# A change to a kernel

A Trainium2 kernel in Tile for eight cores. Each change is traced through the code before it is run; then its result is given, and at the end why.

## The inputs

From the reference program:

~~~python
D_MODEL = 2048
BATCH = 1
SEQ = 1024
DEPTH = 1
GRID_W = 64
CTX_LEN = 256
Q_BLOCK = 128
HEAD_DIM = 128
BRANCH_W = 512
N_BRANCHES = 4
MIX_W = N_BRANCHES * BRANCH_W
A_HEADS = 4
A_KV_HEADS = 2
B_HEADS = 4
NA_KH = 8
NA_KW = 16
C_HEADS = 4
C_KV_HEADS = 2
WINDOW = 128
D_HEADS = 4
MLA_KV_RANK = 512
MLA_NOPE = 128
MLA_ROPE = 64
MLA_V = 128
MLA_QK = MLA_NOPE + MLA_ROPE
ROPE_THETA = 10000.0
EPS = 1e-6
IN_SPLITS = (
    A_HEADS * HEAD_DIM, A_KV_HEADS * HEAD_DIM, A_KV_HEADS * HEAD_DIM, BRANCH_W,
    B_HEADS * HEAD_DIM, B_HEADS * HEAD_DIM, B_HEADS * HEAD_DIM, BRANCH_W,
    C_HEADS * HEAD_DIM, C_KV_HEADS * HEAD_DIM, C_KV_HEADS * HEAD_DIM, BRANCH_W,
    D_HEADS * MLA_QK, MLA_KV_RANK, MLA_ROPE, BRANCH_W,
)
IN_COLS = sum(IN_SPLITS)
kernel_name = 'hybrid_parallel_heads_flow_block'
_drawn_inputs = setup_float32
def setup_float32(seed: int = 0) -> dict:
    key = jax.random.key(0)
    ks = jax.random.split(key, 22)
    f32 = jnp.float32
    def normal(k, shape, scale=1.0):
        return scale * jax.random.normal(k, shape, f32)
    def gain(k, shape):
        return 1.0 + 0.05 * jax.random.normal(k, shape, f32)
    D = D_MODEL
    return {
        'x': normal(ks[0], (BATCH, SEQ, D)),
        'c': normal(ks[1], (BATCH, D)),
        'ctx': normal(ks[2], (BATCH, CTX_LEN, D)),
        'c_ctx': normal(ks[3], (D,)),
        'norm_g': gain(ks[4], (DEPTH, D)),
        'w_ada': normal(ks[5], (DEPTH, D, 3 * D), 0.5 * D ** -0.5),
        'b_ada': normal(ks[6], (DEPTH, 3 * D), 0.01),
        'w_in': normal(ks[7], (DEPTH, D, IN_COLS), D ** -0.5),
        'w_out': normal(ks[8], (DEPTH, MIX_W, D), MIX_W ** -0.5),
        'a_q_g': gain(ks[9], (DEPTH, HEAD_DIM)),
        'a_k_g': gain(ks[10], (DEPTH, HEAD_DIM)),
        'b_q_g': gain(ks[11], (DEPTH, HEAD_DIM)),
        'b_k_g': gain(ks[12], (DEPTH, HEAD_DIM)),
        'b_rpb': normal(ks[13], (DEPTH, B_HEADS, 2 * NA_KH - 1, 2 * NA_KW - 1), 0.1),
        'c_q_g': gain(ks[14], (DEPTH, HEAD_DIM)),
        'c_k_g': gain(ks[15], (DEPTH, HEAD_DIM)),
        'c_sink': normal(ks[16], (DEPTH, C_HEADS), 0.5),
        'd_q_g': gain(ks[17], (DEPTH, MLA_QK)),
        'd_k_g': gain(ks[18], (DEPTH, MLA_QK)),
        'd_kv_g': gain(ks[19], (DEPTH, MLA_KV_RANK)),
        'd_w_uk': normal(ks[20], (DEPTH, MLA_KV_RANK, D_HEADS * MLA_NOPE), MLA_KV_RANK ** -0.5),
        'd_w_uv': normal(ks[21], (DEPTH, MLA_KV_RANK, D_HEADS * MLA_V), MLA_KV_RANK ** -0.5),
    }
def setup_float32(seed=0):
    import zlib
    import numpy as np
    out = dict(_drawn_inputs(seed))
    spreads = {}
    factors = {'ctx': 5.967,
     'norm_g': 8.0,
     'b_ada': 8.0,
     'a_q_g': 8.0,
     'a_k_g': 8.0,
     'b_q_g': 8.0,
     'b_k_g': 8.0,
     'b_rpb': 8.0,
     'c_q_g': 8.0,
     'c_k_g': 8.0,
     'c_sink': 8.0,
     'd_q_g': 8.0,
     'd_k_g': 8.0,
     'd_kv_g': 8.0,
     'd_w_uk': 8.0}
    for name, (base, spread) in spreads.items():
        noise = np.random.default_rng([zlib.crc32(name.encode()), seed]).standard_normal(out[name].shape)
        drawn = base * np.exp(spread * noise) if base else spread * noise
        out[name] = __import__('jax').numpy.asarray(drawn.astype(out[name].dtype))
    for name, factor in factors.items():
        out[name] = (out[name] * factor).astype(out[name].dtype)
    return out
def setup_inputs():
    return {k: jnp.asarray(v).astype(jnp.bfloat16) for k, v in setup_float32(0).items()}
~~~

## The kernel

This version passes the check below. Parts that the changes do not touch are left out, as marked.

~~~python
import ml_dtypes
import numpy as np
from concourse import bass, mybir
from concourse.libnrt import PhysicalAddress, get_dma_mask_from_physical, logical_to_physical_core_id
BF = mybir.dt.bfloat16
FP = mybir.dt.float16
F32 = mybir.dt.float32
ACTF = mybir.ActivationFunctionType
ALU = mybir.AluOpType
AX = mybir.AxisListType
ds = bass.ds
EPS = 1e-6
# ... lines 13 to 55 left out
def kernel(tc, ins, outs):
    nc = tc.nc
    out = outs[0]
    V, S, T, G = nc.vector, nc.scalar, nc.tensor, nc.gpsimd
    ET = mybir.EngineType
    pid = nc.partition_id()
    u = pid % 2
    h = pid // 2
    hp = (pid // 2) % 2
    j = pid // 4
    rope_np, mb_np, mc_np = _tables()
    rope_d = nc.inline_tensor(rope_np.reshape(8, 128, 384).astype(np.float16), name="rope_tab")
# ... lines 68 to 77 left out
    w_ada = ins["w_ada"][0]
    w_out = ins["w_out"][0]
    kp = lambda ap: ap.rearrange("(k p) c -> p k c", p=128)
    def stt(eng, out, in0, scalar, in1, op0, op1, **kw):
        return eng.scalar_tensor_tensor(out, in0, scalar, in1, op0, op1, **kw)
    def bc(ap, n):
        return ap.unsqueeze(1).broadcast_to([128, n, ap.shape[-1]])
    P = tc.sbuf_pool(name="main", bufs=1)
    with P as P:
        def sb(shape, dt, name):
            return P.tile(shape, dt, name=name)
        mod = sb([128, 8, 8], F32, "mod")
# ... lines 90 to 99 left out
        rd_ = sb([128, 10, 580], mybir.dt.uint16, "rd")
        rd = rd_[:].bitcast(FP)
# ... lines 102 to 113 left out
        W1 = P.tile([128, 16, 512], BF, name="W1", tag="wb")
# ... lines 115 to 118 left out
        RP = right.__enter__()
        W3 = RP.tile([128, 16, 512], BF, name="W3", tag="wa3")
        hT = RP.tile([128, 16, 640], FP, name="hT")
# ... lines 122 to 125 left out
        W4 = rt([128, 16, 576], BF, "W4", "wa4")
        W2 = rt([128, 16, 320], BF, "W2")
        hS = rt([128, 16, 256], FP, "hS")
        hD = rt([128, 16, 128], FP, "hD")
        uk = rt([128, 4, 256], BF, "uk")
        grow = rt([128, 1666], BF, "grow")
        gq = rt([128, 576], F32, "gq")
        rq = rt([128, 4, 384], FP, "rq")
        rk = rt([128, 2, 256], FP, "rk")
        rr = rt([128, 128], FP, "rr")
# ... lines 136 to 147 left out
        ) as cc, tc.manual_schedule(engines=engines):
            s_mod, s_ac, s_b, s_d, s_g = cc.sems[:5]
            def send_arms(make, after=None, cc=cc):
                for arm in tc.SwitchCoreId([ET.Pool], n=512):
# ... lines 152 to 154 left out
                    for (dst_rank, src, dst, sem) in make(rank):
# ... lines 156 to 159 left out
                        cc.remote_dma(dst, src, remote_sem=sem, pid=pa.pnc, routing_id=pa.rid, dma_engine_mask=mask)
# ... lines 161 to 163 left out
            def bulk(out, in_, after=None):
                d = nc.sync.dma_start(out=out, in_=in_)
                prev = [after] if after is not None else []
                if len(queue) >= 3:
                    prev.append(queue[-3])
                for p in prev:
                    tc.add_manual_dep(d.ins, p.ins.name, mybir.DependencyInfo(mybir.DependencyClass.Sync, mybir.DependencyReason.DATA),
                                      reason="few loads in flight, so that exchanges pass")
                queue.append(d)
            def load_w(dst, off_expr, n, c2):
                bulk(out=dst[:, c2 * 8:(c2 + 1) * 8, :], in_=kp(w_in[c2 * 1024:(c2 + 1) * 1024, ds(off_expr, n)]))
            def load_w4(q, after=None):
                bulk(after=after, out=W4[:, q * 4:(q + 1) * 4, :], in_=kp(w_in[q * 512:(q + 1) * 512, 5888:6464]))
            st_pool = tc.sbuf_pool(name="start", bufs=1)
            with st_pool as SP, tc.psum_pool(name="ps_start", bufs=1) as PS:
                crow = SP.tile([32, 128], BF, name="crow")
                wa = SP.tile([128, 16, 2, 256], BF, name="wa")
# ... lines 181 to 189 left out
                nc.sync.dma_start(out=crow[16:32, :], in_=ins["c_ctx"].rearrange("(a b) -> a b", b=128))
                nc.sync.dma_start(out=identb[:], in_=id_bf[:, :])
                load_w4(0)
                nc.scalar.dma_start(out=identf[:], in_=id_fp[:, :])
                def load_x(t):
                    bulk(out=xb[t][:], in_=ins["x"][0, ds(u * ((7 - 2 * t) * 128) + t * 128, 128), :])
                bada = ins["b_ada"][0].rearrange("(a b) -> a b", b=128)
                nc.scalar.dma_start(out=crow2[0:2, :], in_=ins["norm_g"][0].rearrange("(a b) -> a b", b=128)[ds(pid * 2, 2), :])
                for s3 in range(3):
# ... lines 199 to 212 stand in the diff
                    if name == "c_sink":
                        nc.gpsimd.dma_start(out=row[:, 1152:1153], in_=ins[name][0:1, ds(h, 1)])
                        pos += 2
# ... lines 216 to 224 stand in the diff
                th = SP.tile([128, 32], F32, name="th")
                S.activation(th[:], ct[:, 0:32], ACTF.Tanh, scale=0.5)
                S.activation(warm[:], epst[:], ACTF.Sqrt)
                th2 = SP.tile([128, 32], F32, name="th2")
                stt(V, th2[:], th[:], 1.0, ct[:, 0:32], ALU.add, ALU.mult)
                V.tensor_scalar(scT[:].rearrange("p a b -> p (a b)"), th2[:], 0.5, None, ALU.mult)
                pc2 = PS.tile([128, 1024], BF, name="pc", tag="tr", bufs=3)
                T.transpose(pc2[:, 0:8], crow2[:], identb[0:8, 0:8])
# ... lines 233 to 238 left out
                def stats(t):
                    xn = SP.tile([128, 2048], FP, name="xn", bufs=3)
                    xns[t] = xn
                    S.activation(xn[:], xb[t][:], ACTF.Square, scale=2048.0 ** -0.5, accum_out=ssx[:, t:t + 1])
                    rsqrt(rsx[:, t:t + 1], ssx[:, t:t + 1])
                    V.tensor_scalar(xn[:], xb[t][:], rsx[:, t:t + 1], None, ALU.mult)
                def transp(t):
                    xn = xns[t]
                    for hf in range(2):
                        pt = PS.tile([128, 8, 128], FP, name="pt", tag="tr", bufs=3)
                        for k8 in range(8):
                            k = hf * 8 + k8
                            T.transpose(pt[:, k8, :], xn[:, k * 128:(k + 1) * 128], identf[:])
                        V.tensor_copy(hT[:, hf * 8:(hf + 1) * 8, t * 128:(t + 1) * 128], pt[:])
                pa = [PS.tile([128, 2], F32, name=f"pa{i}") for i in range(4)]
                def ada(c4):
                    for k in range(c4 * 4, c4 * 4 + 4):
                        for i in range(4):
                            sec, kk = i // 2, i % 2
                            T.matmul(pa[i][:], wa[:, k, sec, kk * 128:(kk + 1) * 128], scT[:, :, k],
                                     start=(k == 0), stop=(k == 15))
                def gains(which):
                    for c0, c1 in which:
                        pg = PS.tile([128, 512], F32, name="pg", tag="tr", bufs=3)
                        T.matmul(pg[:, 0:c1 - c0], orow[:], row[:, c0:c1], start=True, stop=True)
                        if c0 == 0:
                            V.tensor_scalar(gq[:, 0:384], pg[:, 0:384], 128.0 ** -0.5, None, ALU.mult)
                            V.tensor_scalar(gq[:, 384:512], pg[:, 384:512], 192.0 ** -0.5, None, ALU.mult)
                        elif c0 == 512:
                            V.tensor_scalar(gq[:, 512:576], pg[:, 0:64], 192.0 ** -0.5, None, ALU.mult)
                            V.tensor_copy(grow[:, 576:960], pg[:, 64:448])
                        elif c0 == 960:
                            V.tensor_copy(grow[:, 960:1152], pg[:, 0:192])
                            V.tensor_copy(snk[:], pg[:, 192:193])
                        else:
                            V.tensor_copy(grow[:, c0:c1], pg[:, 0:c1 - c0])
# ... lines 275 to 297 stand in the diff
                for c2 in range(2):
                    load_w(W2[:, :, 0:192], h * 192 + 5120, 192, c2)
                    load_w(W2[:, :, 192:320], h * 128 + 2560, 128, c2)
                cc.remote_dma_broadcast_einops(mod[:], sm[:], remote_sem=s_mod, repeat="R p f -> S p R f")
                cc.wait_inc(s_mod, 16, acquire=[mod[:]])
                for i in range(2):
                    o = i * 128
                    G.tensor_tensor(t1k[:, :, o:o + 128], rk[:, :, 0:128], bc(gk[:, o:o + 128], 2), ALU.mult)
                    G.tensor_tensor(t2k[:, :, o:o + 64], rk[:, :, 128:192], bc(gk[:, o + 64:o + 128], 2), ALU.mult)
                    G.tensor_tensor(t2k[:, :, o + 64:o + 128], rk[:, :, 192:256], bc(gk[:, o:o + 64], 2), ALU.mult)
# ... lines 308 to 314 stand in the diff
                    G.tensor_tensor(t1q[:, :, o:o + 128], rq[:, :, 0:128], bc(gq[:, o:o + 128], 4), ALU.mult)
                    G.tensor_tensor(t2q[:, :, o:o + 64], rq[:, :, 128:192], bc(gq[:, o + 64:o + 128], 4), ALU.mult)
                    G.tensor_tensor(t2q[:, :, o + 64:o + 128], rq[:, :, 192:256], bc(gq[:, o:o + 64], 4), ALU.mult)
                G.tensor_copy(t1q[:, :, 256:512], bc(gq[:, 256:512], 4))
# ... lines 319 to 345 stand in the diff
            flip = rt([128, 128], BF, "flip")
            tall = rt([128, 1152], BF, "tall")
            tall2 = rt([128, 1152], BF, "tall2")
            nc.sync.dma_start(out=mct[:].rearrange("p a b -> p (a b)"), in_=mc_d[ds(u, 1), :, :].rearrange("a p f -> (a p) f"))
            nc.sync.dma_start(out=mbt[:].rearrange("p a b -> p (a b)"), in_=mb_d[ds(u, 1), :, :].rearrange("a p f -> (a p) f"))
            Wg = RP.tile([128, 16, 512], BF, name="Wg", tag="wa3")
            for c2 in range(2):
                for i, off in enumerate((1024, 4608, 6464, 3072)):
                    load_w(Wg[:, :, i * 128:(i + 1) * 128], h * 128 + off, 128, c2)
# ... lines 355 to 360 left out
            sg = sb([128, 4, 512], BF, "sg")
# ... lines 362 to 366 left out
            for t in range(4):
                nc.sync.dma_start(out=xr[:, t, :], in_=ins["x"][0, ds(u * ((7 - 2 * t) * 128) + t * 128, 128), ds(h * 512, 512)])
            with tc.sbuf_pool(name="work", bufs=2) as WK, tc.psum_pool(name="ps_proj", bufs=1) as PS:
                def acc():
# ... lines 371 to 384 stand in the diff
                    sq = WK.tile([128, 512], F32, name="sq")
                    S.activation(sq[:, 0:n * 128], ps[:, 0:n * 128], ACTF.Square, scale=128.0 ** -0.5)
                    V.tensor_reduce(ss[:, 0:n], sq[:, 0:n * 128].rearrange("p (a b) -> p a b", b=128), AX.X, ALU.add)
                def rstd_of(ss, n):
# ... lines 389 to 395 left out
                def rope_heads(outap, n, t2, nh, hd):
# ... lines 397 to 401 left out
                    V.tensor_tensor(v3[:, :, 0:half], n3[:, :, half:hd], t3[:, :, 0:half], ALU.mult)
                    V.tensor_tensor(v3[:, :, half:hd], n3[:, :, 0:half], t3[:, :, half:hd], ALU.mult)
                    V.tensor_tensor(outap, outap, v[:, 0:nh * hd], ALU.add)
                stages = []
                def lat(i):
                    st = {}
                    def mm():
# ... lines 409 to 416 stand in the diff
                        sq = WK.tile([128, 512], F32, name="sq")
                        ss = small()
                        S.activation(sq[:], ps[:], ACTF.Square, scale=512.0 ** -0.5, accum_out=ss[:, 0:1])
                        r = rstd_of(ss[:, 0:1], 1)
                        n = WK.tile([128, 512], FP, name="n")
                        stt(V, n[:], ps[:], r[:, 0:1], gkv, ALU.mult, ALU.mult)
                        st["n"] = n
                        sq2 = WK.tile([128, 64], F32, name="sq2")
# ... lines 425 to 434 left out
                    def tr():
# ... lines 436 to 439 left out
                        if i == 0:
                            def mk_d(r):
                                res = []
                                for x in range(8):
# ... lines 444 to 446 left out
                                    else:
                                        res.append((d, sd_[:, 0, :], rd_[:, r + 2, :], s_d))
                                return res
                            send_arms(mk_d)
                            cc.wait_inc(s_d, 96, acquire=[rd_[:]])
                    return mm, vec, tr
                def kv(i):
                    st = {}
# ... lines 455 to 461 stand in the diff
                        sumsq(ps, 2, ss)
                        r = rstd_of(ss[:, 0:2], 2)
                        n = WK.tile([128, 512], FP, name="n")
                        scale_heads(n, ps, r, 2)
                        kk_ = WK.tile([128, 256], FP, name="kk_")
                        if i == 0:
                            V.tensor_tensor(kk_[:], n[:, 0:256], gk[:, 0:256], ALU.mult)
                        else:
                            V.tensor_tensor(kk_[:], n[:, 0:256], t1k[:, i - 1, :], ALU.mult)
                            rope_heads(kk_[:], n[:, 0:256], t2k[:, i - 1, :], 2, 128)
                        S.copy(sac[:, :, i, 128:256].bitcast(BF), ps[:, 256:512].rearrange("p (a b) -> p a b", b=128))
                        st["kk"] = kk_
                    def tr():
                        tp = trp()
                        for b in range(2):
                            T.transpose(tp[:, b * 128:(b + 1) * 128], st["kk"][:, b * 128:(b + 1) * 128], identf[:])
                        V.tensor_copy(sac[:, :, i, 0:128], tp[:, 0:256].rearrange("p (a b) -> p a b", b=128))
                        if i == 2:
                            send_arms(mk_ac)
                            cc.wait_inc(s_ac, 128, acquire=[ra[:], rc[:]])
                    return mm, vec, tr
                def mk_ac(r):
# ... lines 484 to 486 left out
                    for d in order:
# ... lines 488 to 491 left out
                        if d % 2 == us:
                            if hps == 0:
                                res.append((d, sac[:, 1, :, :], rc[:, 0:3, :], s_ac))
                            else:
                                res.append((d, sac[:, 1, 1:3, :], rc[:, 3:5, :], s_ac))
                        elif hps == 0:
                            res.append((d, sac[:, 1, 0, :], rc[:, 5, :], s_ac))
                        else:
                            res.append((d, sac[:, 1, 2, :], rc[:, 6, :], s_ac))
                    return res
                def q1(t):
# ... lines 503 to 509 stand in the diff
                        sumsq(ps, 4, ss)
                        r = rstd_of(ss[:, 0:4], 4)
                        n = WK.tile([128, 384], FP, name="nq")
                        scale_heads(n, ps, r, 3)
                        kb = WK.tile([128, 128], FP, name="kb")
                        stt(V, kb[:], ps[:, 384:512], r[:, 3:4], gk[:, 256:384], ALU.mult, ALU.mult)
                        qq = WK.tile([128, 384], FP, name="qq")
                        V.tensor_tensor(qq[:], n[:], t1q[:, t, 0:384], ALU.mult)
                        rope_heads(qq[:, 0:256], n[:, 0:256], t2q[:, t, 0:256], 2, 128)
                        st["qq"], st["kb"] = qq, kb
                    def tr():
                        tp = trp()
                        for b in range(3):
                            T.transpose(tp[:, b * 128:(b + 1) * 128], st["qq"][:, b * 128:(b + 1) * 128], identf[:])
                        T.transpose(tp[:, 384:512], st["kb"][:], identf[:])
                        V.tensor_copy(qT[:, 0:3, t * 128:(t + 1) * 128], tp[:, 0:384].rearrange("p (a b) -> p a b", b=128))
                        S.copy(sbb[:, t, 0:128], tp[:, 384:512])
                    return mm, vec, tr
                def q2(t):
# ... lines 529 to 535 stand in the diff
                        sq3 = WK.tile([128, 192], F32, name="sq3")
                        S.activation(sq3[:], p2[:, 0:192], ACTF.Square, scale=192.0 ** -0.5, accum_out=ss[:, 0:1])
                        r = rstd_of(ss[:, 0:1], 1)
                        n = WK.tile([128, 192], FP, name="nd")
                        S.mul(n[:], p2[:, 0:192], r[:, 0:1])
                        S.copy(sbb[:, t, 128:256].bitcast(BF), p2[:, 192:320])
                        qq = WK.tile([128, 192], FP, name="qd")
                        V.tensor_tensor(qq[:], n[:], t1q[:, t, 384:576], ALU.mult)
                        rope_heads(qq[:, 128:192], n[:, 128:192], t2q[:, t, 256:320], 1, 64)
                        st["qq"] = qq
                    def tr():
                        tp = trp()
                        T.transpose(tp[:, 0:128], st["qq"][:, 0:128], identf[:])
                        T.transpose(tp[0:64, 128:256], st["qq"][:, 128:192], identf[:])
                        V.tensor_copy(qT[:, 3, t * 128:(t + 1) * 128], tp[:, 0:128])
                        S.copy(qTr[:, t * 128:(t + 1) * 128], tp[0:64, 128:256])
                    return mm, vec, tr
                def bctx():
# ... lines 554 to 561 stand in the diff
                        sumsq(pb, 1, ss)
                        r = rstd_of(ss[:, 0:1], 1)
                        kb = WK.tile([128, 128], FP, name="kb")
                        stt(V, kb[:], pb[:, 0:128], r[:, 0:1], gk[:, 256:384], ALU.mult, ALU.mult)
                        S.copy(sbb[:, 4, 128:256].bitcast(BF), pb[:, 128:256])
                        st["kb"] = kb
                    def tr():
                        tp = trp()
                        T.transpose(tp[:, 0:128], st["kb"][:], identf[:])
                        V.tensor_copy(sbb[:, 4, 0:128], tp[:, 0:128])
                        send_arms(lambda r: [(r ^ 1, sbb[:, 2:5, :], rb[:], s_b)])
                        cc.wait_inc(s_b, 16, acquire=[rb[:]])
                    return mm, vec, tr
                def bias_loads():
                    def mm():
                        V.memset(spad[:], 0.0)
                        nc.gpsimd.dma_start(out=spad[2:17, 48:79], in_=ins["b_rpb"][0, ds(h, 1), :, :].rearrange("a r c -> (a r) c"))
                        nc.gpsimd.dma_start(out=flip[:], in_=flip_d[:, :])
                        nc.gpsimd.dma_start(out=scratch[:, :], in_=spad[:])
                        for qr in range(2):
                            src = bass.AP(tensor=scratch, offset=(1 - qr) * 128, ap=[[1, 64], [128, 18], [1, 64]])
                            nc.gpsimd.dma_start(out=tall[qr * 64:(qr + 1) * 64, :].rearrange("p (a b) -> p a b", b=64), in_=src)
                    return mm, (lambda: None), (lambda: None)
                def gate_ada():
                    st = {}
                    def mm():
                        pg = acc()
                        for i in range(2):
                            for k in range(16):
                                T.matmul(pg[:, i:i + 1], wag[:, k, i * 128:(i + 1) * 128], scT[:, 0, k:k + 1],
                                         start=(k == 0), stop=(k == 15))
                        st["pg"] = pg
                    def vec():
                        V.tensor_tensor(gown[:], st["pg"][:, 0:2], ct[:, 38:40], ALU.add)
                        send_arms(lambda r: [(r, gown[:], gall[:, r % 2, :], s_g), (r ^ 1, gown[:], gall[:, r % 2, :], s_g)])
                        cc.wait_inc(s_g, 32, acquire=[gall[:]])
                    return mm, vec, lambda: None
                def dkv(i):
                    st = {}
                    def mm():
# ... lines 602 to 609 stand in the diff
                        ss = small()
                        sq3 = WK.tile([128, 192], F32, name="sq3")
                        for q in range(2):
                            S.activation(sq3[:, 0:128], ps[:, q * 256:q * 256 + 128], ACTF.Square, scale=192.0 ** -0.5,
                                         accum_out=ss[:, q:q + 1])
                        ss2 = small("ss2")
                        V.tensor_tensor(ss2[:, 0:2].unsqueeze(2), ss[:, 0:2].unsqueeze(2),
                                        rd[:, 2 * i:2 * i + 2, 576:578].bitcast(F32), ALU.add)
                        r = rstd_of(ss2[:, 0:2], 2)
                        st["kx"] = []
                        for q in range(2):
                            kx = WK.tile([128, 192], FP, name="kx", bufs=4)
                            stt(V, kx[:, 0:128], ps[:, q * 256:q * 256 + 128], r[:, q:q + 1], gkd[:, 0:128], ALU.mult, ALU.mult)
                            V.tensor_scalar(kx[:, 128:192], rd[:, 2 * i + q, 512:576], r[:, q:q + 1], None, ALU.mult)
                            st["kx"].append(kx)
                        S.copy(vd[:, 2 * i:2 * i + 2, :], ps[:].rearrange("p (a b) -> p a b", b=256)[:, :, 128:256])
                    def tr():
                        tp = trp()
                        for q in range(2):
                            T.transpose(tp[:, q * 128:(q + 1) * 128], st["kx"][q][:, 0:128], identf[:])
                            T.transpose(tp[0:64, 256 + q * 128:384 + q * 128], st["kx"][q][:, 128:192], identf[:])
                        V.tensor_copy(kd[:, 2 * i:2 * i + 2, :], tp[:, 0:256].rearrange("p (a b) -> p a b", b=128))
                        S.copy(kdr[:, 2 * i:2 * i + 2, :], tp[0:64, 256:512].rearrange("p (a b) -> p a b", b=128))
                    return mm, vec, tr
                def mask_b():
                    def vec():
                        for c3 in range(3):
                            pt = acc()
                            T.matmul(pt[:, 0:384], flip[:], tall[:, c3 * 384:(c3 + 1) * 384], start=True, stop=True)
                            V.tensor_copy(tall2[:, c3 * 384:(c3 + 1) * 384], pt[:, 0:384])
                        for dl in range(-2, 4):
                            off = (8 + 2 * dl) * 64 - u * (4 * dl * 64) if dl >= 0 else (8 + 2 * dl) * 64 + u * (-4 * dl * 64)
                            V.tensor_copy(t2b[:, dl + 2, :], tall2[:, ds(off, 128)])
                        for i, (jq, kt) in enumerate(B_PAIRS):
                            V.tensor_tensor(mbt[:, i, :], mbt[:, i, :], t2b[:, kt - jq + 2, :], ALU.add)
                    return (lambda: None), vec, (lambda: None)
                def gate_rows():
                    def mm():
                        dg = WK.tile([128, 4, 128], FP, name="dg", bufs=1)
                        for i in range(4):
                            V.tensor_scalar(dg[:, i, :], identf[:], gall[:, i // 2, i % 2:i % 2 + 1], None, ALU.mult)
                        ps = acc()
# ... lines 652 to 671 stand in the diff
        for q in range(4):
            nc.sync.dma_start(out=wo[:, q * 4:(q + 1) * 4, :], in_=kp(w_out[q * 512:(q + 1) * 512, ds(h * 512, 512)]))
        late = tc.sbuf_pool(name="late", bufs=1, side="right", reuse_waits="tile")
        LP = late.__enter__()
        ro = LP.tile([128, 4, 4, 4, 128], BF, name="ro")
        rf = LP.tile([128, 2, 4, 4, 512], BF, name="rf")
        with tc.collective(replica_groups=[list(range(8))], shared_outs=[ro[:], rf[:]], sems=9) as cc2, \
                tc.manual_schedule(engines=engines):
            s_o = cc2.sems[0:5]
            s_f = cc2.sems[5:9]
            with tc.sbuf_pool(name="attn", bufs=2) as AT, tc.psum_pool(name="ps_attn", bufs=1) as PS:
# ... lines 683 to 689 left out
                class Unit:
# ... lines 691 to 713 left out
                    def scores(self):
# ... lines 715 to 719 left out
                        if self.slot in (0, 2):
                            for c0 in range(0, 10, 4):
                                c1 = min(c0 + 4, 10)
# ... lines 723 to 728 left out
                        else:
                            for c0 in range(0, self.nt, 4):
                                c1 = min(c0 + 4, self.nt)
# ... lines 732 to 771 left out
                    def values(self):
                        if self.slot == 0:
                            tiles_of[self.jq] = (bank("pv", "pv"), AT.tile([128, 512], FP, name="o16"), AT.tile([128, 4, 128], BF, name="ot"))
                        pv, o16, _ = tiles_of[self.jq]
# ... lines 776 to 779 left out
                def gate(i):
                    st = {}
                    def part(a, b):
                        def f():
# ... lines 784 to 788 left out
                            if b == 16:
                                th = AT.tile([128, 512], F32, name="thg")
# ... lines 791 to 794 left out
                def ship(jq, s0, s1, sem):
                    def f():
                        _, o16, ot = tiles_of[jq]
                        tp = bank("to", "tp", FP)
                        for s in range(s0, s1):
                            T.transpose(tp[:, s * 128:(s + 1) * 128], o16[:, s * 128:(s + 1) * 128], identf[:])
                        stt(V, ot[:, s0:s1, :], tp[:, s0 * 128:s1 * 128].rearrange("p (a b) -> p a b", b=128), 0.5,
                            sg[:, s0:s1, jq * 128:(jq + 1) * 128], ALU.mult, ALU.mult)
                        def mk(r):
                            hs = r // 2
                            return [(d, ot[:, s0:s1, :], ro[:, jq, hs, s0:s1, :], sem) for d in (r, r ^ 2, r ^ 4, r ^ 6)]
                        send_arms(mk, cc=cc2)
                        cc2.wait_inc(sem, 48, acquire=[ro[:, jq, :, s0:s1, :]])
                    return f
                def project(t):
                    st = {}
                    def part(a, b):
                        def f():
# ... lines 813 to 818 left out
                            if b == 16:
                                tf = AT.tile([128, 512], F32, name="tf")
                                of = AT.tile([128, 512], BF, name="of")
                                V.tensor_tensor(tf[:], po[:], gtb[:], ALU.mult)
                                V.tensor_tensor(of[:], tf[:], xr[:, t, :], ALU.add)
                                send_arms(lambda r: [(0, of[:], rf[:, r % 2, t, r // 2, :], s_f[t])],
                                          after=lambda r: cc2.wait_inc(s_f[t], 96, acquire=[rf[:, :, t, :, :]]) if r == 0 else None, cc=cc2)
                                for us in range(2):
                                    gt = t if us == 0 else 7 - t
                                    nc.sync.dma_start(out=out[0, gt * 128:(gt + 1) * 128, :],
                                                      in_=rf[:, us, t, :, :].rearrange("p a b -> p (a b)"), cond=(pid == 0))
                        return f
# ... lines 831 to 840 stand in the diff
                    part = project(jq)
                    fill[n + 2][0].append(part(0, 6))
# ... lines 843 to 849 stand in the diff
                units[1].softmax()
                for i, un in enumerate(units):
                    un.transposes()
                    un.denominator()
                    if i + 2 < 16:
                        units[i + 2].scores()
                    for f in fill[i][0]:
# ... lines 857 to 868 left out
~~~

## The check

Each version is built for the chip and then run in the instruction-level simulator with its race detector on. The run must end, and the outputs must be finite and agree with the reference within bounds. A version can fail by a data race, a semaphore race, a deadlock, NaN or inf, wrong values, a read of memory that it has not written, or a refusal by the build. The simulator fills memory that was never written with NaN and refuses most reads of bytes that still belong to an earlier tile. Tile gives a tile its slot at its first write; tiles of one tag take their slots in the order in which the code first writes them, while other ready work may be reordered; a deadlock over slots is found when the kernel is built.

## Change 1, to the kernel above

~~~diff
--- before.py
+++ after.py
@@ -199,14 +199,17 @@
                     nc.scalar.dma_start(out=crow2[2 + 2 * s3:4 + 2 * s3, :], in_=bada[ds(pid * 2 + 16 * s3, 2), :])
                 bulk(out=xb[4][:], in_=ins["ctx"][0, ds(u * 128, 128), :])
                 load_x(0)
-                load_x(1)
-                for c4 in range(4):
-                    rows = slice(c4 * 512, (c4 + 1) * 512)
+                for c2 in range(2):
                     for sec in range(2):
-                        bulk(out=wa[:, c4 * 4:(c4 + 1) * 4, sec, :],
-                             in_=kp(w_ada[rows, ds(pid * 256 + sec * 2048, 256)]))
-                load_x(2)
-                load_x(3)
+                        bulk(out=wa[:, c2 * 8:(c2 + 1) * 8, sec, :],
+                             in_=kp(w_ada[c2 * 1024:(c2 + 1) * 1024, ds(pid * 256 + sec * 2048, 256)]))
+                for t in (1, 2, 3):
+                    load_x(t)
+                for q in range(1, 4):
+                    load_w4(q)
+                nc.sync.dma_start(out=rk[:], in_=rope_d[ds(u * 4 + hp * 2, 2), :, 0:256].rearrange("t p f -> p t f"))
+                nc.sync.dma_start(out=rr[:], in_=rope_d[ds(u * 4 + h, 1), :, 256:384].rearrange("t p f -> (t p) f"))
+                nc.sync.dma_start(out=rq[:], in_=rope_d[ds(u * 4, 4), :, :].rearrange("t p f -> p t f"))
                 pos = 0
                 for name, n in (("a_q_g", 128), ("c_q_g", 128), ("b_q_g", 128), ("d_q_g", 192), ("a_k_g", 128),
                                 ("c_k_g", 128), ("b_k_g", 128), ("d_k_g", 192), ("c_sink", 1), ("d_kv_g", 512)):
@@ -216,9 +219,6 @@
                     else:
                         nc.gpsimd.dma_start(out=row[:, pos:pos + n], in_=ins[name][0:1, :])
                         pos += n
-                nc.gpsimd.dma_start(out=rk[:], in_=rope_d[ds(u * 4 + hp * 2, 2), :, 0:256].rearrange("t p f -> p t f"))
-                nc.gpsimd.dma_start(out=rr[:], in_=rope_d[ds(u * 4 + h, 1), :, 256:384].rearrange("t p f -> (t p) f"))
-                nc.gpsimd.dma_start(out=rq[:], in_=rope_d[ds(u * 4, 4), :, :].rearrange("t p f -> p t f"))
                 pc = PS.tile([128, 1024], BF, name="pc", tag="tr", bufs=3)
                 T.transpose(pc[:, 0:32], crow[:], identb[0:32, 0:32])
                 V.tensor_copy(ct[:, 0:32], pc[:, 0:32])
@@ -275,23 +275,19 @@
                 stats(4)
                 transp(4)
                 stats(0)
-                ada(0)
                 transp(0)
-                ada(1)
-                stats(1)
                 gains([(512, 960), (960, 1154)])
-                transp(1)
-                ada(2)
-                ada(3)
+                for c4 in range(4):
+                    ada(c4)
                 smv = sm[:].rearrange("p (kk w) -> p kk w", kk=2)
                 for kk in range(2):
                     V.tensor_scalar(smv[:, kk, 0:2], pa[2 + kk][:], b1[:, kk:kk + 1], ct[:, 32 + kk:33 + kk], ALU.add, ALU.mult)
                     last = V.tensor_scalar(smv[:, kk, 2:4], pa[kk][:], ct[:, 34 + kk:35 + kk], None, ALU.add)
-                for q in range(1, 4):
-                    load_w4(q, last if q == 1 else None)
                 for c2 in range(2):
                     for i, off in enumerate((512, 4096, 768, 4352)):
                         load_w(W3[:, :, i * 128:(i + 1) * 128], j * 128 + off, 128, c2)
+                bulk(out=uk[:, :, 0:128], in_=kp(ins["d_w_uk"][0][:, ds(h * 128, 128)]))
+                bulk(out=uk[:, :, 128:256], in_=kp(ins["d_w_uv"][0][:, ds(h * 128, 128)]))
                 for c2 in range(2):
                     for i, off in enumerate((0, 3584, 1536, 2048)):
                         load_w(W1[:, :, i * 128:(i + 1) * 128], h * 128 + off, 128, c2)
@@ -308,7 +304,7 @@
                 G.tensor_tensor(t1r[:], rr[:, 0:64], gkd[:, 128:192], ALU.mult)
                 G.tensor_tensor(t2r[:, 0:32], rr[:, 64:96], gkd[:, 160:192], ALU.mult)
                 G.tensor_tensor(t2r[:, 32:64], rr[:, 96:128], gkd[:, 128:160], ALU.mult)
-                stats(2)
+                stats(1)
                 gains([(0, 512), (1154, 1666)])
                 for i in range(2):
                     o = i * 128
@@ -319,27 +315,26 @@
                 G.tensor_tensor(t1q[:, :, 512:576], rq[:, :, 256:320], bc(gq[:, 512:576], 4), ALU.mult)
                 G.tensor_tensor(t2q[:, :, 256:288], rq[:, :, 320:352], bc(gq[:, 544:576], 4), ALU.mult)
                 G.tensor_tensor(t2q[:, :, 288:320], rq[:, :, 352:384], bc(gq[:, 512:544], 4), ALU.mult)
+                m = lambda k, w: mod[:, k // 2, (k % 2) * 4 + w:(k % 2) * 4 + w + 1]
+                def modulate(eng, k, c0, c1, a, b):
+                    if eng is S:
+                        S.activation(hT[:, k, c0:c1], hT[:, k, c0:c1], ACTF.Identity, bias=m(k, b), scale=m(k, a))
+                    else:
+                        V.tensor_scalar(hT[:, k, c0:c1], hT[:, k, c0:c1], m(k, a), m(k, b), ALU.mult, ALU.add)
+                transp(1)
+                stats(2)
                 transp(2)
                 stats(3)
+                for k in range(16):
+                    modulate(S if k % 3 == 2 else V, k, 512, 640, 1, 3)
                 transp(3)
-                m = lambda k, w: mod[:, k // 2, (k % 2) * 4 + w:(k % 2) * 4 + w + 1]
                 for k in range(16):
-                    if k % 3 == 2:
-                        S.activation(hT[:, k, 512:640], hT[:, k, 512:640], ACTF.Identity, bias=m(k, 3), scale=m(k, 1))
-                    else:
-                        V.tensor_scalar(hT[:, k, 512:640], hT[:, k, 512:640], m(k, 1), m(k, 3), ALU.mult, ALU.add)
-                for k in range(16):
-                    if k % 3 == 2:
-                        S.activation(hT[:, k, 0:512], hT[:, k, 0:512], ACTF.Identity, bias=m(k, 2), scale=m(k, 0))
-                    else:
-                        V.tensor_scalar(hT[:, k, 0:512], hT[:, k, 0:512], m(k, 0), m(k, 2), ALU.mult, ALU.add)
+                    modulate(S if k % 3 == 2 else V, k, 0, 512, 0, 2)
                     if k % 4 == 3:
                         k0 = k - 3
                         V.tensor_copy(hD[:, k0:k0 + 4, :], hT[:, k0:k0 + 4, ds(h * 128, 128)])
                 for c4 in range(4):
                     G.tensor_copy(hS[:, c4 * 4:(c4 + 1) * 4, :], hT[:, c4 * 4:(c4 + 1) * 4, ds(hp * 256, 256)])
-            bulk(out=uk[:, :, 0:128], in_=kp(ins["d_w_uk"][0][:, ds(h * 128, 128)]))
-            bulk(out=uk[:, :, 128:256], in_=kp(ins["d_w_uv"][0][:, ds(h * 128, 128)]))
             wag = rt([128, 16, 256], BF, "wag", "wa4")
             bulk(out=wag[:], in_=kp(w_ada[:, ds(pid * 256 + 4096, 256)]))
             spad = rt([24, 128], BF, "spad")
@@ -371,14 +366,20 @@
                     return PS.tile([128, 512], F32, name="acc", tag="acc", bufs=6)
                 def trp():
                     return PS.tile([128, 1024], FP, name="trp", tag="trp", bufs=2)
+                clock = [0.0]
+                pending = []
+                def tick(w):
+                    clock[0] += w
+                    while pending and pending[0][0] <= clock[0]:
+                        pending.pop(0)[1]()
+                def mm_(ps, lhs, rhs, w, **kw):
+                    T.matmul(ps, lhs, rhs, **kw)
+                    tick(w)
                 def group(items):
                     for c in range(2):
-                        for ps, lhs, rhs in items:
+                        for ps, lhs, rhs, n in items:
                             for k in range(c * 8, c * 8 + 8):
-                                T.matmul(ps, lhs(k), rhs(k), start=(k == 0), stop=(k == 15))
-                def proj(ps, lhs, rhs):
-                    for k in range(16):
-                        T.matmul(ps, lhs(k), rhs(k), start=(k == 0), stop=(k == 15))
+                                mm_(ps, lhs(k), rhs(k), n / 512, start=(k == 0), stop=(k == 15))
                 def small(name="ss"):
                     return WK.tile([128, 8], F32, name=name, bufs=4)
                 def sumsq(ps, n, ss):
@@ -409,8 +410,8 @@
                         st["ps"], st["pk"] = acc(), acc()
                         lhs = (lambda k: hD[:, k, :]) if i == 0 else (lambda k: hT[:, k, 512:640])
                         for k in range(16):
-                            T.matmul(st["ps"][:], lhs(k), W4[:, k, 0:512], start=(k == 0), stop=(k == 15))
-                            T.matmul(st["pk"][:, 0:64], lhs(k), W4[:, k, 512:576], start=(k == 0), stop=(k == 15))
+                            mm_(st["ps"][:], lhs(k), W4[:, k, 0:512], 1.0, start=(k == 0), stop=(k == 15))
+                            mm_(st["pk"][:, 0:64], lhs(k), W4[:, k, 512:576], 0.125, start=(k == 0), stop=(k == 15))
                         return []
                     def vec():
                         ps, pk = st["ps"], st["pk"]
@@ -455,7 +456,7 @@
                     def mm():
                         st["ps"] = acc()
                         lhs = (lambda k: hT[:, k, 512:640]) if i == 0 else (lambda k: hS[:, k, (i - 1) * 128:i * 128])
-                        return [(st["ps"][:], lhs, lambda k: W3[:, k, :])]
+                        return [(st["ps"][:], lhs, lambda k: W3[:, k, :], 512)]
                     def vec():
                         ps = st["ps"]
                         ss = small()
@@ -503,7 +504,7 @@
                     st = {}
                     def mm():
                         st["ps"] = acc()
-                        return [(st["ps"][:], lambda k: hT[:, k, t * 128:(t + 1) * 128], lambda k: W1[:, k, :])]
+                        return [(st["ps"][:], lambda k: hT[:, k, t * 128:(t + 1) * 128], lambda k: W1[:, k, :], 512)]
                     def vec():
                         ps = st["ps"]
                         ss = small()
@@ -529,7 +530,7 @@
                     st = {}
                     def mm():
                         st["ps"] = acc()
-                        return [(st["ps"][:, 0:320], lambda k: hT[:, k, t * 128:(t + 1) * 128], lambda k: W2[:, k, :])]
+                        return [(st["ps"][:, 0:320], lambda k: hT[:, k, t * 128:(t + 1) * 128], lambda k: W2[:, k, :], 320)]
                     def vec():
                         p2 = st["ps"]
                         ss = small()
@@ -554,8 +555,8 @@
                     st = {}
                     def mm():
                         st["pb"] = acc()
-                        proj(st["pb"][:, 0:128], lambda k: hT[:, k, 512:640], lambda k: W1[:, k, 384:512])
-                        proj(st["pb"][:, 128:256], lambda k: hT[:, k, 512:640], lambda k: W2[:, k, 192:320])
+                        group([(st["pb"][:, 0:128], lambda k: hT[:, k, 512:640], lambda k: W1[:, k, 384:512], 128)])
+                        group([(st["pb"][:, 128:256], lambda k: hT[:, k, 512:640], lambda k: W2[:, k, 192:320], 128)])
                     def vec():
                         pb = st["pb"]
                         ss = small()
@@ -602,8 +603,8 @@
                         ps = acc()
                         for q in range(2):
                             for k in range(4):
-                                T.matmul(ps[:, q * 256:(q + 1) * 256], rd[:, 2 * i + q, k * 128:(k + 1) * 128], uk[:, k, :],
-                                         start=(k == 0), stop=(k == 3))
+                                mm_(ps[:, q * 256:(q + 1) * 256], rd[:, 2 * i + q, k * 128:(k + 1) * 128], uk[:, k, :], 0.5,
+                                    start=(k == 0), stop=(k == 3))
                         st["ps"] = ps
                     def vec():
                         ps = st["ps"]
@@ -652,20 +653,29 @@
                         T.matmul(ps[:], ones[:], dg[:].rearrange("p a b -> p (a b)"), start=True, stop=True)
                         S.copy(gtb[:], ps[:])
                     return mm, (lambda: None), (lambda: None)
-                stages = [[lat(1)], [lat(0)], [kv(0), kv(1), kv(2)], [q1(0), q1(1)], [dkv(0), dkv(1), dkv(2)], [bias_loads()],
-                          [q1(2), q1(3)], [dkv(3), dkv(4)], [gate_ada()], [q2(0), q2(1)], [q2(2), q2(3)], [mask_b()], [gate_rows(), bctx()]]
-                prev = []
+                def gate_early(i):
+                    st = {}
+                    def mm():
+                        st["ps"] = acc()
+                        return [(st["ps"][:], lambda k: Wg[:, k, i * 128:(i + 1) * 128], lambda k: hT[:, k, 0:512], 512)]
+                    def vec():
+                        th = WK.tile([128, 512], F32, name="thg")
+                        S.activation(th[:], st["ps"][:], ACTF.Tanh, scale=0.5)
+                        stt(V, sg[:, i, :], th[:], 1.0, st["ps"][:], ALU.add, ALU.mult)
+                    return mm, vec, None
+                stages = [[lat(1)], [lat(0)], [kv(0), kv(1), kv(2)], [q1(0), q1(1)], [q1(2), q1(3)], [bias_loads()],
+                          [dkv(0), dkv(1), dkv(2)], [gate_ada()], [q2(0), q2(1)], [dkv(3), dkv(4)], [q2(2), q2(3)], [mask_b()],
+                          [gate_rows(), bctx()], [gate_early(0)], [gate_early(1)]]
                 for st in stages:
                     items = []
                     for mm, vec, tr in st:
                         items += mm() or []
                     group(items)
-                    for tr in prev:
-                        tr()
-                    for mm, vec, tr in st:
+                    for x, (mm, vec, tr) in enumerate(st):
                         vec()
-                    prev = [x[2] for x in st]
-                for tr in prev:
+                        if tr:
+                            pending.append((clock[0] + 15 + 6 * x, tr))
+                for _, tr in pending:
                     tr()
         inner.__exit__(None, None, None)
         wo = P.tile([128, 16, 512], BF, name="wo", tag="wb")
@@ -831,10 +841,10 @@
                     return part
                 units = [Unit(slot, jq) for jq in range(4) for slot in range(4)]
                 fill = {i: ([], []) for i in range(17)}
-                for i in range(4):
+                for i in (2, 3):
                     a, b = gate(i)
-                    fill[i][0].append(a)
-                    fill[i][1].append(b)
+                    fill[2 * i - 4][0].append(a)
+                    fill[2 * i - 3][0].append(b)
                 for jq in range(3):
                     n = 4 * (jq + 1)
                     fill[n][1].append(ship(jq, 0, 4, s_o[jq]))
@@ -843,7 +853,7 @@
                     fill[n + 2][1].append(part(6, 10))
                     fill[n + 3][0].append(part(10, 16))
                 last = project(3)
-                fill[15][1].append(ship(3, 0, 3, s_o[3]))
+                fill[15][0].append(ship(3, 0, 3, s_o[3]))
                 units[0].scores()
                 units[0].softmax()
                 units[1].scores()
~~~

### Trace

1. Hunks in diff order.
 - Start loads: `wa` comes in four bulks of 8 k-rows. `xb[1..3]` follow, then `load_w4(1..3)`. `rk`, `rr`, `rq` move from the gpsimd queue to sync.
 - Stats/ada: `stats(1)` and `transp(1)` move down, W4 loads lose `after=last`, `uk` bulks move up.
 - `modulate` helper: columns 512:640 before `transp(3)`, 0:512 after.
 - `clock`/`pending`/`tick`/`mm_`: each `tr` is emitted inside later matmul groups. Tags `acc` (6), `trp` (2), and WK tags.
 - `group` items gain a width; `proj` goes; lat, kv, q1, q2, bctx, dkv adapted.
 - `gate_early(0,1)` writes `sg[:, 0:2]`; stage order changes; `prev` goes.
 - `fill`: gates 2 and 3 only; `ship(3, 0, 3)` moves to `fill[15][0]`.

2. Start loads. `wa[:, c2*8:(c2+1)*8, sec, :]` is [128, 8, 256], and `kp` of 1024 rows by 256 columns gives p=128, k=8, c=256. The two c2 and two sec cover k 0..15. `ada(c4)` reads k = 4c4..4c4+3 afterwards in the code. `rk`, `rr`, `rq` keep shapes and sources and are written before the `G.tensor_tensor` reads. W4 quarter 0 loads first and q 1..3 follow, before `lat`. Removed wait: `last` only delayed a load into W4, whose bytes have no earlier reader in the printed lines. Bulk gating uses only `queue[-3]`, so an edge always points back to an earlier load.

3. Could `xn` (bufs=3) jam? First writes run 4, 0, 1, 2, 3. `stats(2)` needs the slot of 4, read by `transp(4)`, emitted before it; `stats(3)` needs the slot of 0, read by `transp(0)`, also earlier. Between `stats(1)` and `transp(1)` only `gains` uses PSUM tag `tr`, and its copies precede. This closes.

4. `modulate`. For columns 512:640 the writer is `transp(4)`, emitted first; `m(k, 1)` and `m(k, 3)` read `mod` after `cc.wait_inc(s_mod, 16, acquire=[mod[:]])`. Columns 0:512 come after `transp(3)`. The scalar and bias operands are [128, 1] F32 slices, legal on ACT and DVE. `hD` copies still follow their four k rows.

5. Now the clock by hand. `lat(1)`: 16 × 1.125 = 18; its `tr` is due at 33. `lat(0)`: to 36, its `tr` due 51. `kv(0..2)`: 48, to 84; `tr` of lat(0) fires at 51, before any kv `vec`. kv `tr`s are due 99, 105, 111. `q1(0), q1(1)`: 32, to 116; all three fire. q1 `tr`s due 131, 137. `q1(2), q1(3)`: to 148, firing both. Their own are due 163, 169. `bias_loads` leaves the clock at 148. `dkv(0..2)`: 3 × 8 × 0.5 = 12, to 160. Nothing fires, since `pending[0][0]` is 163. So all three dkv `vec`s are emitted while q1(2) and q1(3) have not yet been transposed. dkv `tr`s are due 175, 181, 187.

6. Is an exchanged buffer read before its wait? `rd_` is acquired at `cc.wait_inc(s_d, 96, ...)` emitted at 51, dkv reads at 148. `kv(2)` sends at 111, after `sac` for i = 0, 1, 2. `bctx` `tr` is due 237 and fires in `gate_early(1)`, which runs to 248; by then `sbb` rows 2 and 3 are filled by the q1 and q2 `tr`s (the last, q2(3), due 229). Nothing is left pending. The order holds.

7. Does kv's `kk_` (two slots, three tiles) jam? `vec` of kv(2) on VectorE waits for the transposes of kv(0), 15 matmuls into q1(0). Those need a `trp` slot; earlier `trp` tiles belong to lat, whose `tr`s come before vec kv on VectorE. TensorE gets there: acc holds 3 kv + 2 q1 = 5 of 6. No cycle here.

8. The same question for dkv, where `kx = WK.tile([128, 192], FP, name="kx", bufs=4)` meets six tiles: dkv(0) takes two, dkv(1) two, and the first `stt(V, kx[:, 0:128], ...)` of dkv(2) needs a slot held by dkv(0). dkv(0)'s tiles are last read by `T.transpose(tp[:, ...], st["kx"][q]...)` in its `tr`, at clock 175. VectorE stands at dkv(2)'s `stt` until then.

9. What must TensorE pass to reach 175? After the dkv matmuls: gate_ada's matmuls (acc: dkv 3 + 1), then q2(0) and q2(1) (6 of 6, no jam). In q2(0), 160 + 5 × 0.625 = 163.125 emits `tr` of q1(2), taking one `trp` slot. 169.375 emits `tr` of q1(3), taking the other. At 175.0 `tr` of dkv(0) needs a third `trp` tile, and `trp` has `bufs=2`.

10. Who frees a `trp` slot? q1's `tr` ends in `V.tensor_copy(qT[:, 0:3, ...], tp[:, 0:384]...)` and an `S.copy`. The `S.copy` can run, but the VectorE copies for q1(2) and q1(3) are emitted at 163 and 169, behind dkv(2)'s `vec` at 160. VectorE is strict FIFO per the Trainium skill's TensorE page. So: dkv(2)'s `stt` waits for dkv(0)'s transposes; these wait for a `trp` slot; that waits for q1(2)'s or q1(3)'s VectorE copy; that stands behind the `stt`. A cycle.

11. Does the earlier order avoid it? There, `for tr in prev: tr()` emitted q1(0) and q1(1)'s transposes and copies before dkv's `vec`, so `trp` was free when dkv(0)'s `tr` came. The new `tick` removed that ordering. Could VectorE take the q1 copies first? The block runs under `tc.manual_schedule(engines=engines)`; the list `engines` is left out. If VectorE is in it, emission order stands and the cycle is certain; were it left free, ready copies could go ahead.

12. Remaining places. `gate_early` writes `sg[:, 0:2]` from [128, 512] acc tiles, with `Wg` loaded earlier; it is read first in `ship`. Gates 2 and 3 finish by `fill[3][0]`, before `fill[4][1]` ships. `ship(3, 0, 3)` in `fill[15][0]` needs slots 0..2, units 12..14; where `values` runs relative to `fill` is left out. Group accumulations lie in separate banks from `trp`, so interleaved transposes clear no bits of theirs.

13. Weighing: the loads, the modulation and the gates close. The cycle between `kx` (4 slots) and `trp` (2 slots) in the dkv(0..2) stage does not depend on timing, only on VectorE's emission order, which the manual schedule is expected to fix. The forecast is a deadlock over slots, found at the build.

Verdict before the run: it deadlocks (chance of passing: 8 in 100).

### Result

The version deadlocked.

~~~text
concourse.bass_interp.DeadlockException: Deadlock detected!
Tile trp_10306 (needed by I-10307, InstMatmult from kernel.py::630) is waiting for a slot of tag 'trp' (without tag= or offset=, a tile's tag is its name) of pool 'ps_proj' (bufs=2); all of that tag's slots are held by trp_10273, trp_10290.
Tile kx_9199 (needed by I-9200, InstTensorScalarPtr from kernel.py::82) is waiting for a slot of tag 'kx' (without tag= or offset=, a tile's tag is its name) of pool 'work' (bufs=4); all of that tag's slots are held by kx_9167, kx_9170, kx_9183, kx_9186.
Tile wo_11158 (needed by I-11159, InstDMACopy from kernel.py::683) is waiting for a slot of tag 'wb' of pool 'main' (bufs=1); all of that tag's slots are held by W1_127.
If the tiles on a line above must be live at the same time, raise bufs= for their tag or give some of them another tag.
Core 0, ins I-9201, InstTensorScalarPtr from kernel.py::624 deadlocked waiting for instruction I-9200, InstTensorScalarPtr from kernel.py::82 to start in instruction I-9201
Core 0, ins I-9203, InstTensorScalarPtr from kernel.py::82 deadlocked waiting for instruction I-9201, InstTensorScalarPtr from kernel.py::624 to start in instruction I-9203
Core 0, ins I-9203, InstTensorScalarPtr from kernel.py::82 deadlocked waiting for instruction I-9200, InstTensorScalarPtr from kernel.py::82 to start in instruction I-9203
Core 0, ins I-9204, InstTensorScalarPtr from kernel.py::624 deadlocked waiting for instruction I-9203, InstTensorScalarPtr from kernel.py::82 to start in instruction I-9204
Core 0, ins I-9205, InstTensorCopy from kernel.py::626 deadlocked waiting for instruction I-9203, InstTensorScalarPtr from kernel.py::82 to complete in instruction I-9205
Core 0, ins I-9205, InstTensorCopy from kernel.py::626 deadlocked waiting for instruction I-9200, InstTensorScalarPtr from kernel.py::82 to complete in instruction I-9205
[cut]
~~~

## Trying a fix

Steps 8 to 10 found it: kx_9199 is dkv(2)'s first tile, its four slots full; trp_10306 is dkv(0)'s, behind trp_10273 and trp_10290 of q1(2) and q1(3). The wo_11158 line follows. Six kx slots free VectorE; thg drops one to pay for them.

~~~diff
--- before.py
+++ after.py
@@ -620,5 +620,5 @@
                         st["kx"] = []
                         for q in range(2):
-                            kx = WK.tile([128, 192], FP, name="kx", bufs=4)
+                            kx = WK.tile([128, 192], FP, name="kx", bufs=6)
                             stt(V, kx[:, 0:128], ps[:, q * 256:q * 256 + 128], r[:, q:q + 1], gkd[:, 0:128], ALU.mult, ALU.mult)
                             V.tensor_scalar(kx[:, 128:192], rd[:, 2 * i + q, 512:576], r[:, q:q + 1], None, ALU.mult)
@@ -660,5 +660,5 @@
                         return [(st["ps"][:], lambda k: Wg[:, k, i * 128:(i + 1) * 128], lambda k: hT[:, k, 0:512], 512)]
                     def vec():
-                        th = WK.tile([128, 512], F32, name="thg")
+                        th = WK.tile([128, 512], F32, name="thg", bufs=1)
                         S.activation(th[:], st["ps"][:], ACTF.Tanh, scale=0.5)
                         stt(V, sg[:, i, :], th[:], 1.0, st["ps"][:], ALU.add, ALU.mult)
~~~

All six kx tiles fit, so VectorE passes dkv(2) and reaches the q1 copies. dkv(3) and dkv(4) reuse slots whose transposes are emitted at 175 and 181, before their vec at 188. Space falls: 768 bytes more for kx, 2048 fewer for thg. One thg slot is safe, since its stt precedes the next activation. The left-out attention lines, with moved gates and ship, remain the main risk. Chance of passing: 79 in 100.

The patched version passed the check.

The run confirms that the patched version builds and agrees with the reference; it was not run on a chip. The patch cures the slot cycle and keeps the deferred transposes. It gives up 768 bytes a partition for `kx`, and any overlap of `gate_early(1)`'s `S.activation` with `gate_early(0)`'s `stt`. The `bufs=1` hunk saves 2048 bytes; no run tested either hunk alone, so a need for that space is not proven.

## Why change 1 failed

A tile's first write waits until a slot of its tag is free, and where `tc.manual_schedule` fixes the engine's order, everything later on the same engine waits with it. The slots per tag come from the message; the strict FIFO of VectorE comes from the Trainium skill's TensorE page. In the kernel before the change `for tr in prev` emitted the transposes and copies of q1(0) and q1(1), the stage just before, ahead of the `vec` of dkv(0) to dkv(2).

On a chip. The build stops while the instructions are being ordered, so no program exists and nothing reaches a chip.

The trace in hindsight. Steps 8 to 10 decided it. Step 10 is partly false: "The `S.copy` can run". `dkv(2)`'s `S.copy(vd...)`, emitted at 160, is I-9205, which the message shows waiting for I-9203 and I-9200, so q1's later `S.copy` likely stands behind it; the cycle is unchanged. Step 7 is false in "15 matmuls into q1(0)": `group` alternates by eights, so the fifteenth is q1(1)'s seventh; its conclusion stands. Step 6 is false in that the q2 `tr`s fill `sbb`: q2 writes `sbb[:, t, 128:256]` in its `vec`, emitted at 208 for q2(3), and only q1's half is written in a `tr`; that is still before 237, so its conclusion stands.

Step 11 rested on the left-out `engines`; the deadlock shows that emission order held. Step 12 left open where `values` runs; the patched version passes with those lines unchanged, so wherever it runs, the check finds no fault there.

To carry over. When the readers of a tile, such as transposes, are deferred, recount for each tag how many tiles are live before the deferred reader is emitted. If a writer must wait for a slot, check whether anything that the deferred reader itself waits for, such as the copy that frees a PSUM slot, stands behind that writer on the same in-order engine.
